# A change to a kernel

A Trainium2 kernel in raw Bass. Each change is traced through the code before it is run; then its result is given, and at the end why.

## The inputs

From the reference program:

~~~python
D_MODEL = 2048
BATCH = 1
SEQ = 512
DEPTH = 2
DEC_BATCH = 8
DEC_SEQ = 4
PAST_LEN = 2048
PAGE_SIZE = 128
N_META = 16
N_A_LAYERS = DEPTH // 2
N_B_LAYERS = DEPTH - N_A_LAYERS
GLA_HEADS = 4
GLA_KEY_DIM = D_MODEL // 2
GLA_VAL_DIM = D_MODEL
GLA_DK = GLA_KEY_DIM // GLA_HEADS
GLA_DV = GLA_VAL_DIM // GLA_HEADS
GATE_RANK = 16
GATE_LOGIT_NORM = 16.0
GLA_CHUNK = 64
GLA_IN_WIDTH = 2 * GLA_KEY_DIM + 2 * GLA_VAL_DIM + GATE_RANK
HEAD_DIM = 64
N_Q_HEADS = D_MODEL // HEAD_DIM
N_KV_HEADS = 8
GROUP = N_Q_HEADS // N_KV_HEADS
Q_WIDTH = N_Q_HEADS * HEAD_DIM
KV_WIDTH = N_KV_HEADS * HEAD_DIM
WINDOW = 128
BLOCK = 128
RMS_EPS = 1e-6
NEG_INF = -1e30
kernel_name = 'yoco_gla_swa_sink_step'
_drawn_inputs = setup_inputs
def setup_inputs(seed: int = 0) -> dict:
    key = jax.random.key(seed)
    ks = jax.random.split(key, 20)
    def nrm(k, shape, scale):
        return jax.random.normal(k, shape, jnp.float32) * scale
    win = min(WINDOW, PAST_LEN)
    return {
        'x_prompt': nrm(ks[0], (BATCH, SEQ, D_MODEL), 1.0),
        'x_sample': nrm(ks[1], (DEC_BATCH, DEC_SEQ, D_MODEL), 1.0),
        'state_gla': nrm(ks[2], (N_A_LAYERS, DEC_BATCH, GLA_HEADS, GLA_DK, GLA_DV), 1.0),
        'cache_k_win': nrm(ks[3], (DEC_BATCH, win, N_KV_HEADS, HEAD_DIM), 1.0),
        'cache_v_win': nrm(ks[4], (DEC_BATCH, win, N_KV_HEADS, HEAD_DIM), 1.0),
        'meta_tokens': nrm(ks[5], (N_META, D_MODEL), 1.0),
        'norm_a': 1.0 + nrm(ks[6], (N_A_LAYERS, D_MODEL), 0.02),
        'w_in_a': nrm(ks[7], (N_A_LAYERS, D_MODEL, GLA_IN_WIDTH), D_MODEL ** -0.5),
        'w_gk2_a': nrm(ks[8], (N_A_LAYERS, GATE_RANK, GLA_KEY_DIM), GATE_RANK ** -0.5),
        'b_gk2_a': nrm(ks[9], (N_A_LAYERS, GLA_KEY_DIM), 0.02),
        'onorm_a': 1.0 + nrm(ks[10], (N_A_LAYERS, GLA_DV), 0.02),
        'w_out_a': nrm(ks[11], (N_A_LAYERS, GLA_VAL_DIM, D_MODEL), GLA_VAL_DIM ** -0.5),
        'norm_kv': 1.0 + nrm(ks[12], (D_MODEL,), 0.02),
        'w_kv': nrm(ks[13], (D_MODEL, 2 * KV_WIDTH), D_MODEL ** -0.5),
        'norm_b': 1.0 + nrm(ks[14], (N_B_LAYERS, D_MODEL), 0.02),
        'w_in_b': nrm(ks[15], (N_B_LAYERS, D_MODEL, 2 * Q_WIDTH), D_MODEL ** -0.5),
        'sinks_b': nrm(ks[16], (N_B_LAYERS, N_Q_HEADS), 1.0),
        'w_out_b': nrm(ks[17], (N_B_LAYERS, Q_WIDTH, D_MODEL), Q_WIDTH ** -0.5),
        'norm_f': 1.0 + nrm(ks[18], (D_MODEL,), 0.02),
    }
def setup_inputs(seed=0):
    import zlib
    import numpy as np
    out = dict(_drawn_inputs(seed))
    spreads = {}
    factors = {'b_gk2_a': 6.489,
     'onorm_a': 5.239,
     'norm_kv': 2.926,
     'norm_b': 8.0,
     'sinks_b': 64.0,
     'norm_f': 8.055}
    for name, (base, spread) in spreads.items():
        noise = np.random.default_rng([zlib.crc32(name.encode()), seed]).standard_normal(out[name].shape)
        drawn = base * np.exp(spread * noise) if base else spread * noise
        out[name] = jnp.asarray(drawn.astype(out[name].dtype))
    for name, factor in factors.items():
        out[name] = (out[name] * factor).astype(out[name].dtype)
    return out
~~~

## The kernel

This version passes the check below. Parts that the changes do not touch are left out, as marked.

~~~python
import numpy as np
import concourse.bass as bass
from concourse import mybir
from contextlib import ExitStack
FP32 = mybir.dt.float32
FP16 = mybir.dt.float16
I32 = mybir.dt.int32
BF16 = mybir.dt.bfloat16
ALU = mybir.AluOpType
ACT = mybir.ActivationFunctionType
AX = mybir.AxisListType
P = 128
DM = 2048
NK = DM // P
# ... lines 15 to 18 left out
HALF = TOK // 2
LIVE = SEQ + SMP
HALF_B = LIVE // 2
NT = SEQ // P
# ... lines 23 to 31 left out
HD = 64
EPS = 1e-6
# ... lines 34 to 43 left out
KVP = OUT_A3 + NK
SWA = KVP + 8
OUT_B = SWA + 4 * KV
U_HEAD = 12
U_OUTA = U_HEAD * HEADS
U_KV = U_OUTA + NK
LOADS_KV = U_OUTA // 2 + 24
U_SWA = U_KV + 8
U_OUT = U_SWA + 4 * KV
MAGIC = 0x5F3759DF
# ... lines 54 to 56 left out
X_OA, X_KV, X_B, X_OUT = NK, 2 * NK, 3 * NK, 4 * NK
def first(x):
    return isinstance(x, int) and x == 0
def head_unit_at(h, j):
    k = j - 2
    return U_HEAD * h + j, U_HEAD // 2 * h + j // 2, USES * h + k + 1 + (0 if k < 7 else 1 if k == 7 else 2)
def kv_unit_at(j):
    return U_KV + j, LOADS_KV + j // 2, KVP + (j - 1 if j else -4)
def outa_shape(m):
    k0, tiles, base, n0 = (0, 2, OUT_A, 2 * m) if m < 8 else (8, 4, OUT_A2, 4 * (m - 8)) if m < 12 else (12, 4, OUT_A3, 4 * (m - 12))
# ... lines 67 to 71 left out
        done = OUT_A - 1 + m
    elif m < 10:
        done = OUT_A + 2 * (m - 1)
    elif m < 14:
        done = OUT_A2 + 4 * (m - 9)
    else:
        done = OUT_A3 + 4 * (m - 13)
    loads = U_OUTA // 2 + (2 * (m // 2 + 1) if m < 8 else 8 + 4 * ((m - 8) // 2 + 1)) - 1
    return U_OUTA + m, loads, done
def out_unit_at(i, j):
    return U_OUT + 4 * i + j, LOADS_KV + (U_OUT - U_KV) // 2 + 2 * i + j // 2, OUT_B + 4 * i + j - 1
# ... lines 83 to 85 left out
    parts, where, at = [], {}, 0
# ... lines 87 to 123 left out
    def __init__(self, sem, base=0):
        self.sem, self.base, self.n = sem, base, 0
# ... lines 126 to 131 left out
    def link(self, eng, ins):
        self.inc(ins)
        eng.wait_ge(self.sem, self.value)
def yoco_kernel(nc, I, OUTS):
    ctx = ExitStack()
    _, where = consts_array()
    with ctx:
        def sb(name, shape, dt=FP32):
            return ctx.enter_context(nc.sbuf_tensor(name, shape, dt))
        def sem(name):
            return ctx.enter_context(nc.semaphore(name))
        def sems(name, n):
            return [sem(f"{name}{k}") for k in range(n)]
        H = sb("H", [P, NK, TOK])
        O = sb("O", [P, NK, TOK])
        W = sb("W", [P, WR, NK, P])
        CST = sb("CST", [P, max(b for _, b in where.values())])
        ones = sb("ones", [P, P])
        RB = sb("RB", [P, TOK])
# ... lines 151 to 155 left out
        acc = sb("acc", [P, TOK])
        SCL = sb("SCL", [P, 4, 4])
# ... lines 158 to 161 left out
        out_fix = sb("out_fix", [P, 4])
# ... lines 163 to 166 left out
        ident = C("ident")
# ... lines 168 to 182 left out
        tn = junk[:, 0:3 * TOK].rearrange("p (a b) -> p a b", a=3)
        NV = take([P])
        nv_sq = take([3 * NK])
        diag = take([5, P])
# ... lines 187 to 216 left out
        xs = take([4, TOK])
        sqa = take([2, TOK])
# ... lines 219 to 223 left out
        to = take([4, TOK])
        top[0] = 0
        kdup = take([KV, TOK])
# ... lines 227 to 239 left out
        PP = [ctx.enter_context(nc.psum_tensor(f"PP{n}", [P, 2, 512], FP32)) for n in range(2)]
        BS = ctx.enter_context(nc.psum_tensor("BS", [P, 2, 512], FP32))
        B0, B1 = BS[:, 0, :], BS[:, 1, :]
        B2, B3 = [ctx.enter_context(nc.psum_tensor(f"B{n}", [P, 512], FP32)) for n in (2, 3)]
        x0T = nc.dram_tensor("x0T", (NK, P, TOK), FP32, kind="Internal").ap()
        x1T = nc.dram_tensor("x1T", (NK, P, TOK), FP32, kind="Internal").ap()
# ... lines 246 to 251 stand in the diff
        w_hi, w_ready = sem("w_hi"), sem("w_ready")
        o_summed, os_ready, os_done, os_step = sem("o_summed"), sem("os_ready"), sem("os_done"), sem("os_step")
        gs_ready, gs_done, gs_step = sem("gs_ready"), sem("gs_done"), sem("gs_step")
        t_even, t_odd = sem("t_even"), sem("t_odd")
        t_ready_x, x_hi, glr_step, gate_done = sem("t_ready_x"), sem("x_hi"), sem("glr_step"), sem("gate_done")
        wglr_in, gk2_in = sem("wglr_in"), sem("gk2_in")
        proj_done, pp_free = sem("proj_done"), sems("pp_free", 2)
        setup, sink_rows, passed, stage_step = sem("setup"), sem("sink_rows"), sem("passed"), sem("stage_step")
        vecs_done, vecs_kept = sem("vecs_done"), sem("vecs_kept")
        row_ss, rs_dve = sem("row_ss"), sem("rs_dve")
        diag_ready, bc_done, rb_ready = sem("diag_ready"), sem("bc_done"), sem("rb_ready")
        h_ready, x0_out, glr_kept = sem("h_ready"), sems("x0_out", 2), sem("glr_kept")
        th_ready, vtr_done, vn_kept = sem("th_ready"), sem("vtr_done"), sem("vn_kept")
# ... lines 265 to 278 left out
        xs_in, sq_a, acc_done, x1_out, acc_zero = (sems("xs_in", 4), sem("sq_a"), sem("acc_done"), sems("x1_out", 4),
                                                   sem("acc_zero"))
# ... lines 281 to 290 left out
        xg_ready, yt_done, y_kept, y_scaled, y_out = (sem("xg_ready"), sem("yt_done"),
                                                                sem("y_kept"), sem("y_scaled"), sem("y_out"))
        ds = bass.ds
        COLS = [slice(t * P, (t + 1) * P) for t in range(NT)] + [slice(SEQ, TOK)]
        WID = [P] * NT + [EXT]
        LIVE_COLS = COLS[0:NT] + [slice(SEQ, LIVE)]
        LIVE_WID = [P] * NT + [SMP]
        def halves(ap):
            return ap.rearrange("p (c n) -> p c n", c=2)
        def PV(k, half=HALF):
            return PP[k % 2][:, :, 0:half]
        def tile(buf, n):
            return buf[:, n, :] if isinstance(n, int) else buf[:, ds(n, 1), :].rearrange("p a n -> p (a n)")
        def bank4(b, w=P):
            return b[:, 0:4 * w].rearrange("p (a n) -> p a n", a=4)
# ... lines 306 to 318 left out
        def parts(buf, n):
            v = buf[:, n, :].bitcast(FP16)
            return v[:, 0:TOK], v[:, TOK:2 * TOK]
        def w_parts(b):
            v = W[:, 2 + b].rearrange("p k n -> p (k n)").bitcast(FP16)
            v = v.rearrange("p (s k n) -> p s k n", s=2, k=NK)
            return v[:, 0], v[:, 1]
        def unscale(j, kind=1):
            return SCL[:, j % 4, kind:kind + 1]
        def alone(eng):
            eng.sem_inc(passed, 1)
        ss_c, ms_c, lg_c, rs_c, nt_c = (small[:, 40 + 5 * k:45 + 5 * k] for k in range(5))
# ... lines 331 to 384 left out
        def _(pe):
# ... lines 386 to 396 left out
            def x_rows(t):
# ... lines 398 to 404 stand in the diff
            def block_sum(u, j, out, freed=None):
                pe.wait_ge(w_summed, u + 1)
                if freed is not None:
                    pe.wait_ge(pp_free[j % 2], freed)
                alone(pe)
                top_half = WSUM[:].bitcast(BF16)[:, 2 * (j % 2) + 1:2 * (j % 2) + 2]
                mm(out, ones[:].bitcast(BF16)[:, 1:2 * P:2], top_half, start=True, stop=True).then_inc(block_summed, 1)
# ... lines 412 to 418 left out
            mm(B3[:, 32:40], sx[0:KV, :], ident[0:KV, 0:KV], start=True, stop=True).then_inc(vecs_done, 1)
            x_rows(2)
            pe.wait_ge(vecs_kept, 2)
# ... lines 422 to 433 stand in the diff
                mm(B0[:, 0:1], ones[:], OS[:, 0:1], start=True, stop=True).then_inc(gs_done, 1)
            def low_rank():
# ... lines 436 to 450 left out
            def project(at, j, use, half, src, fresh=None, ks=(0, NK), after=None, cols=HALF):
                u = at[0]
                w_high, w_low = w_parts(j % 2)
                for k in range(*ks):
# ... lines 455 to 464 left out
                    for w, x, s_, e in ((w_high, high, k == 0, False), (w_high, low, False, False),
                                        (w_low, high, False, k == NK - 1)):
                        for c in range(2):
# ... lines 468 to 473 stand in the diff
                after = None
                if j < U_HEAD - 1 or more:
# ... lines 476 to 660 left out
            def head_step(i, h, totals=False):
                rec, proj = i is not None, h is not None
                def piece(n, parts):
                    a, b = n * (NK // parts), (n + 1) * (NK // parts)
                    if proj:
                        head_unit(h, a // NK, (a % NK, (b - 1) % NK + 1), True)
# ... lines 667 to 675 stand in the diff
                    elif rec:
# ... lines 677 to 718 left out
# ... lines 719 to 733 stand in the diff
# ... lines 734 to 822 left out
            def group_step(i, last=False):
                def piece(n, h):
                    if not last:
                        a = NK // 2 * (n % 2) + NK // 4 * h
                        group_piece(i, n // 2, a, a + NK // 4)
                    elif n < 6:
                        a = (0, 3, 6, 9, 12, 14, 16)[2 * (n % 3) + h:][:2]
                        group_piece(i, n // 3, *a)
                cache_keys(i)
                for n in range(8):
# ... lines 833 to 835 left out
                    piece(n, 1)
                    if 2 <= n < NB + 2:
# ... lines 838 to 843 stand in the diff
                group_step(i)
            group_step(KV - 1, True)
            def y_rows(i, j):
                n4 = 4 * i + j
                pe.wait_ge(xg_ready, n4 + 1)
                a, b = ((B0, B2), (B1, B3))[j % 2]
                if j >= 2 or j < 0 or not first(i):
                    pe.wait_ge(y_kept, 2 * (n4 - 1))
                for t in range(NT):
                    transpose(a[:, COLS[t]], xg[:, j % 2, COLS[t]])
                transpose(b[0:SMP, 0:P], xg[:, j % 2, SEQ:LIVE]).then_inc(yt_done, 1)
            pe.wait_ge(b_gated, (NT + GRP) * KV)
            def out_tiles(i, more=True):
                for j in range(4):
# ... lines 858 to 866 stand in the diff
            out_tiles(0)
            with pe.Fori(1, NK // 4 - 1) as i:
# ... lines 869 to 879 stand in the diff
            A = nc.scalar.activation
            act.wait_ge(setup, 1)
            for s, t in enumerate((NT, 0, 1, 2, 3)):
                n = WID[t]
                act.wait_ge(x_in[t], 16 if t < NT else 32)
                if s:
                    act.wait_ge(row_ss, s)
                A(junk[0:n, :], XR[0:n, t, :], ACT.Square, accum_out=ss_c[0:n, t:t + 1]).then_inc(row_ss, 1)
                if s == 3:
# ... lines 889 to 897 stand in the diff
                    act.wait_ge(block_summed, at[0] - 1)
# ... lines 899 to 909 stand in the diff
                unit_high(at_fn(*base, j), j)
                if not last:
                    unit_sum(at_fn(*base, j + 1), j + 1)
            def prepare_high(at_fn, base, j):
                unit_high(at_fn(*base, j), j)
            def prepare_sum(at_fn, base, j):
                unit_sum(at_fn(*base, j), j)
            def x_high(buf, src, n, base, cols=TOK):
# ... lines 918 to 936 stand in the diff
            def low_rank_high():
                act.wait_ge(gs_step, 15)
                A(lr_parts[:, 0, :, 0:RANK], wglr, ACT.Copy, scale=out_fix[:, 0:1]).then_inc(lr_kept, 1)
# ... lines 940 to 954 left out
            def head_gate(h, j):
                after = None
                if j >= 2:
                    after = gate_done, 4 * h + j - 1
                elif not first(h):
                    after = vtr_done, 4 * h
                gate(tile(O, VT * h + j), TH, j, USES * h + j + 1, after)
# ... lines 962 to 1028 left out
            def head_step(i, h, split=False):
                rec = i is not None
                if rec:
# ... lines 1032 to 1041 stand in the diff
                        elif n == 5:
                            end_decay(i)
                        elif n == 7:
                            kd_keep(i)
# ... lines 1046 to 1055 stand in the diff
                        prepare_sum(head_unit_at, (h,), 6 + t // 2)
# ... lines 1057 to 1150 left out
            def root(n):
                act.wait_ge(n_dve, n + 2)
# ... lines 1153 to 1169 stand in the diff
                    A(halves(kdup[0:HD, 2 * j, :]), PV(j)[0:HD], ACT.Copy, scale=un).then_inc(th_ready, 1)
                    A(halves(kdup[HD:P, 2 * j, :]), PV(j)[0:HD], ACT.Copy, scale=un).then_inc(th_ready, 1)
                else:
# ... lines 1173 to 1178 stand in the diff
            nc.scalar.copy(kwx[0:SMP, :], B0[0:SMP, :]).then_inc(kw_kept, 1)
# ... lines 1180 to 1213 left out
            def group_step(i, last=False):
                act.wait_ge(kct_done, i + 1)
                nc.scalar.copy(kcat[:, :, 0:P], bank4(B0)).then_inc(kcat_ready, 1)
                for n in range(8):
# ... lines 1218 to 1228 left out
                    elif n in (1, 4):
# ... lines 1230 to 1235 stand in the diff
                A(wjunk[:, 0:2 * LIVE].rearrange("p (a n) -> p a n", a=2), o, ACT.Square,
# ... lines 1237 to 1243 left out
                group_step(i)
# ... lines 1245 to 1257 stand in the diff
                      scale=GV[:, ds(G_F + 4 * i + j, 1)]).then_inc(xg_ready, 1)
# ... lines 1259 to 1270 left out
        def _(dve):
            V = nc.vector
            TT, TS, STT = V.tensor_tensor, V.tensor_scalar, V.scalar_tensor_tensor
# ... lines 1274 to 1278 left out
            def newton(y, x, tmp, tally):
                tally.link(dve, TT(tmp, y, y, ALU.mult))
                tally.link(dve, TT(tmp, tmp, x, ALU.mult))
                tally.link(dve, TS(tmp, tmp, -0.5, 1.5, ALU.mult, ALU.add))
                tally.link(dve, TT(y, y, tmp, ALU.mult))
# ... lines 1284 to 1286 left out
            def x_rows(t, banks=(0, 1, 2, 3)):
                for b in banks:
                    dve.wait_ge(proj_done, 4 * t + b + 1)
                    V.tensor_copy(O[:, 4 * b:4 * b + 4, COLS[t]], bank4(PP[b // 2][:, b % 2, :])).then_inc(pp_free[b // 2], 1)
# ... lines 1291 to 1298 left out
            def scale_of(out, total, x, half, guess, factor, tally):
                tally.link(dve, TS(x, total, factor ** -2, 1e-36, ALU.mult, ALU.max))
                tally.link(dve, TS(half.bitcast(I32), x.bitcast(I32), 1, None, ALU.logical_shift_right))
                tally.link(dve, TS(guess.bitcast(I32), half.bitcast(I32), -1, MAGIC, ALU.mult, ALU.add))
                tally.link(dve, TS(out.bitcast(I32), guess.bitcast(I32), HI_EXP, None, ALU.bitwise_and))
# ... lines 1304 to 1310 stand in the diff
            scale_of(GS[:], B3[:, 64:67], step[:, 0, :], step[:, 1, :], step[:, 2, :], X_MAX, gt)
            gt.link(dve, V.reciprocal(undo[:, 0:3, 0], GS[:]))
            for k, f in ((1, 1.0), (2, 0.5), (3, 1 / 16)):
                gt.link(dve, TS(undo[:, 0:3, k], undo[:, 0:3, 0], f, None, ALU.mult))
# ... lines 1315 to 1330 stand in the diff
                dve.wait_ge(block_summed, u + 1)
                t = Tally(w_step, 6 * u)
                x, half, guess = (step[:, k, 0:1] for k in range(3))
                scale_of(SCL[:, j % 4, 0:1], total, x, half, guess, W_MAX, t)
                t.link(dve, V.reciprocal(x, SCL[:, j % 4, 0:1]))
                t.link(dve, TS(SCL[:, j % 4, 1:4], undo[:, norm, 1:4], x, None, ALU.mult))
            def unit_low(at, j, halves_=(0, 1)):
                for c in halves_:
                    ks = slice(c * NK // 2, (c + 1) * NK // 2)
                    high, low = w_parts(j % 2)
                    dve.wait_ge(w_hi, 2 * at[0] + c + 1)
                    STT(out=low[:, ks], in0=W[:, j % 2, ks], scalar=SCL[:, j % 4, 0:1], in1=high[:, ks], op0=ALU.mult,
                        op1=ALU.subtract).then_inc(w_ready, 1)
# ... lines 1344 to 1350 stand in the diff
            def x_tile(n):
                if n >= 3:
                    dve.wait_ge(h_ready, n - 2)
# ... lines 1354 to 1371 stand in the diff
            V.memset(attx, 0.0).then_inc(setup, 1)
# ... lines 1373 to 1393 left out
            def head_gate(h, j):
                gate(tile(O, VT * h + j), TH, j, (pp_free[j % 2], 8 + 7 * h + j // 2 + 1))
# ... lines 1396 to 1597 left out
            def head_step(i, h, split=False):
                rec = i is not None
                def prepare(j, part):
                    if part == 0:
                        unit_scale(head_unit_at(h, j), j, 3 if split and j == U_HEAD else 0)
                    unit_low(head_unit_at(h, j), j, (part,))
                if rec:
                    head_top(i)
# ... lines 1606 to 1615 stand in the diff
                    if rec:
# ... lines 1617 to 1642 left out
                def prepare(m, part):
                    unit_low(outa_unit_at(m), m, (part,))
# ... lines 1645 to 1698 left out
            for m in range(12, NK):
                outa_add(m, 0)
                unit_scale(outa_unit_at(m + 1), m + 1, 3 if m < NK - 1 else 1, B2[:, 300:301])
                for nn in range(1, 4):
# ... lines 1703 to 1714 stand in the diff
            def normed(g, n, base):
                dve.wait_ge(h_ready, base + n - 3)
# ... lines 1717 to 1720 left out
            for n in range(NK + 1):
                if n < NK:
# ... lines 1723 to 1747 stand in the diff
# ... lines 1748 to 1842 left out
            def group_step(i, last=False):
# ... lines 1844 to 1847 left out
                for n in range(8):
# ... lines 1849 to 1875 left out
                    if last and n == 5:
# ... lines 1877 to 1882 stand in the diff
# ... lines 1883 to 1886 left out
            def keep_rows(i, j):
                n4 = 4 * i + j
                dve.wait_ge(yt_done, n4 + 1)
                a, b = ((B0, B2), (B1, B3))[j % 2]
                V.tensor_copy(YR[:, 0:NT, ds(n4 * P, P)], bank4(a)).then_inc(y_kept, 1)
                V.tensor_copy(YR[0:SMP, NT, ds(n4 * P, P)], b[0:SMP, 0:P]).then_inc(y_kept, 1)
# ... lines 1893 to 1896 left out
            x, half, guess = (step[:, k, 0:1] for k in range(3))
            scale_of(out_fix[:, 1:2], B2[:, 0:1], x, half, guess, W_MAX, t)
# ... lines 1899 to 1914 stand in the diff
                    dve.wait_ge(xs_in[j], 16 * (i + 1))
                    if j >= 2 or not first(i):
# ... lines 1917 to 1923 stand in the diff
                out_tiles(i)
# ... lines 1925 to 1936 left out
        def _(pool):
# ... lines 1938 to 1952 left out
            def store_state(h, s):
# ... lines 1954 to 1956 left out
                G.dma_start(dst, S0[:, s % SR, :, :]).then_inc(s0_out[s % SR], 16)
# ... lines 1958 to 1972 stand in the diff
            pool.wait_ge(x0_out[1], 48)
# ... lines 1974 to 2025 left out
            def residual(base, src, dst, half, cols):
# ... lines 2027 to 2030 left out
                def body(i, more):
                    for j in range(4):
                        n = 4 * i + j
                        pool.wait_ge(pp_free[j % 2], 8 + half + 2 * i + j // 2 + 1)
                        if more and src is not None:
                            s_ = src[ds(n + 4, 1)].rearrange("a p n -> (a p) n")
                            alone(pool)
                            G.dma_start(xs[:, j, :], s_).then_inc(xs_in[j], 16)
                        if dst is not None:
# ... lines 2040 to 2052 stand in the diff
            residual(0, None, x1T, OUT_A3 // 2, TOK)
            pool.wait_ge(rb_ready, 2)
# ... lines 2055 to 2132 left out
def kernel(**inputs):
# ... lines 2134 to 2137 left out
    for name in _INS:
        a = np.ascontiguousarray(inputs[name])
        arrays[f"in_{name}"] = a
        ins[name] = nc.dram_tensor(f"in_{name}", a.shape, mybir.dt.from_np(a.dtype), kind="ExternalInput").ap()
    table, _ = consts_array()
    arrays["in_consts"] = table
    ins["consts"] = nc.dram_tensor("in_consts", table.shape, FP32, kind="ExternalInput").ap()
# ... lines 2145 to 2148 left out
~~~

## The check

Each version is built for the chip and then run in the instruction-level simulator with its race detector on. The run must end, and the outputs must be finite and agree with the reference within bounds. A version can fail by a data race, a semaphore race, a deadlock, NaN or inf, wrong values, a read of memory that it has not written, or a refusal by the build. The simulator fills memory that was never written with NaN and refuses most reads of bytes that still belong to an earlier tile. The race detector takes semaphore waits and drains, with what follows from them, as order. Queue order serves between TensorE's matmuls and transposes, except in the row-tile case below; on another engine it does not order a compute instruction's write after an earlier compute instruction's read, whatever the distance. It also counts as data races, when nothing orders them, two engines on one PSUM bank and 32-partition quadrant, reads included; two matmuls from different row tiles of one tiling mode into one bank and quadrant; and two Pool instructions in which different Q7 cores both read or both write the same 16 partitions, the cores being counted from each operand's start partition. A wait on an engine's compute instruction covers its earlier compute instructions. Most reads of SBUF or PSUM bytes last written under another tensor's name are refused, padding included.

## Change 1, to the kernel above

~~~diff
--- before.py
+++ after.py
@@ -246,6 +246,7 @@
         cst_in, x_in, vec_in = sem("cst_in"), sems("x_in", 5), sem("vec_in")
         id_in, xe_done, xe_kept = sem("id_in"), sem("xe_done"), sem("xe_kept")
         lr_summed, lr_kept = sem("lr_summed"), sem("lr_kept")
+        pair_half = sem("pair_half")
         w_staged = sems("w_staged", 2)
         oa_summed, oa_done, oa_step = sem("oa_summed"), sem("oa_done"), sem("oa_step")
         w_summed, block_summed, w_step = sem("w_summed"), sem("block_summed"), sem("w_step")
@@ -398,7 +399,7 @@
                 pe.wait_ge(x_in[t], 16)
                 for b in range(4):
                     if t:
-                        pe.wait_ge(pp_free[b // 2], 2 * (t - 1) + 2 if t == NT - 1 else 2 * (t - 1) + b % 2 + 1)
+                        pe.wait_ge(pp_free[b // 2], 2 * (t - 1) + b % 2 + 1)
                     for n in range(4 * b, 4 * b + 4):
                         last = transpose(PP[b // 2][:, b % 2, (n % 4) * P:(n % 4 + 1) * P], XR[:, t, n * P:(n + 1) * P])
                     last.then_inc(proj_done, 1)
@@ -422,12 +423,13 @@
             pe.wait_ge(gs_ready, 2)
             mm(B3[:, 64:67], ones[:], GS[:], start=True, stop=True).then_inc(gs_done, 1)
             x_rows(3)
-            block_sum(0, 0, B2[:, 0:1])
             pe.wait_ge(xe_kept, 2)
             pe.wait_ge(diag_ready, 5)
             for t in range(NT):
                 mm(B0[:, COLS[t]], ones[:], diag[:, t, :], start=True, stop=True)
             mm(B1[:, 0:EXT], ones[0:EXT, :], diag[0:EXT, NT, 0:EXT], start=True, stop=True).then_inc(bc_done, 1)
+            block_sum(0, 0, B2[:, 100:101])
+            block_sum(1, 1, B2[:, 101:102])
             def low_rank_total():
                 pe.wait_ge(lr_summed, 1)
                 pe.wait_ge(rb_ready, 1)
@@ -468,6 +470,31 @@
                             last = mm(PP[j % 2][:, c, 0:cols], w[:, k, :], x[:, c * cols:(c + 1) * cols], start=s_, stop=e)
                 if ks[1] == NK:
                     last.then_inc(proj_done, 1)
+            LAG = 3
+            def pair(at_fn, base, half, src, fresh, total, cols=HALF):
+                uses = at_fn(*base, 0), at_fn(*base, 1)
+                for s in range(NK + LAG):
+                    if s == 4:
+                        block_sum(at_fn(*base, 2)[0], 2, total)
+                    for j in range(2):
+                        k = s - LAG * j
+                        if not 0 <= k < NK:
+                            continue
+                        if k % (NK // 2) == 0:
+                            pe.wait_ge(w_ready, 2 * uses[j][0] + 1 + 2 * k // NK)
+                        if k == 0:
+                            pe.wait_ge(pp_free[j], 8 + half)
+                        if j == 0:
+                            pe.wait_ge(h_ready, fresh + k + 1)
+                        (w_high, w_low), (high, low) = w_parts(j), parts(src, k)
+                        for w, x, s_, e in ((w_high, high, k == 0, False), (w_high, low, False, False),
+                                            (w_low, high, False, k == NK - 1)):
+                            for c in range(2):
+                                last = mm(PP[j][:, c, 0:cols], w[:, k, :], x[:, c * cols:(c + 1) * cols], start=s_, stop=e)
+                        if k == NK - 1:
+                            last.then_inc(proj_done, 1)
+                        elif j == 0 and k == NK // 2 - 1:
+                            last.then_inc(pair_half, 1)
             def use_of(j):
                 return j if j < 8 else j + 2
             def head_unit(h, j, ks, more):
@@ -667,9 +694,12 @@
                     else:
                         outa_blocks(a // NK, a % NK, (b - 1) % NK + 1)
                 for n in range(8):
-                    piece(n, 2)
-                    if first(h) and n in (1, 5, 7):
-                        (low_rank_total, low_rank, low_rank_join)[n // 3]()
+                    if not first(h) or n > 3:
+                        piece(n, 2)
+                    elif n == 0:
+                        pair(head_unit_at, (0,), 0, H, 0, B3[:, 300:301])
+                    if first(h) and n in (3, 5, 7):
+                        (low_rank_total, low_rank, low_rank_join)[n // 2 - 1]()
                     if rec and n < 7:
                         scores(i, n)
                         n == 6 and scores(i, 7)
@@ -719,15 +749,19 @@
             head_step(HEADS - 1, None)
             for m in range(12, NK):
                 outa_blocks(m, 0, NK)
+            block_sum(U_KV + 1, 1, B3[:, 300:301])
             def mean_square():
-                for c, b in enumerate((B0, B1)):
-                    last = mm(b[:, 0:HALF], ones[:], acc[:, c * HALF:(c + 1) * HALF], start=True, stop=True)
+                for q, x in enumerate((acc[:], sqa[:, 0, :], sqa[:, 1, :])):
+                    pe.wait_ge(acc_done, NK - 2) if q == 0 else pe.wait_ge(sq_a, NK - 2 + q)
+                    for c, b in enumerate((B0, B1)):
+                        last = mm(b[:, 0:HALF], ones[:], x[:, c * HALF:(c + 1) * HALF], start=(q == 0), stop=(q == 2))
                 last.then_inc(ms_done, 1)
-            pe.wait_ge(acc_done, NK)
             mean_square()
             for j in range(8):
-                project(kv_unit_at(j), j, j, KVP // 2, O, fresh=X_KV if j == 0 else None,
-                        after=(U_KV + j + 1, 8 + KVP // 2 + (j + 1) // 2))
+                if j == 0:
+                    pair(lambda n: kv_unit_at(n), (), KVP // 2, O, X_KV, B2[:, 300:301])
+                elif j > 1:
+                    project(kv_unit_at(j), j, j, KVP // 2, O, after=(U_KV + j + 1, 8 + KVP // 2 + (j + 1) // 2))
                 if j >= 5:
                     v = j - 5
                     pe.wait_ge(pp_free[v % 2], 8 + KVP // 2 + (4 + v) // 2 + 1)
@@ -838,6 +872,8 @@
                         batch_pv(i, n - 2)
                     if 1 <= n < NB + 1:
                         batch_pt(i, n - 1)
+                    if last and n == 6:
+                        block_sum(U_OUT + 1, 1, PP[1][:, 1, 300:301], 8 + OUT_B // 2)
             for j in (2, 3):
                 group_piece(-1, j, 0, NK)
             with pe.Fori(0, KV - 1) as i:
@@ -858,9 +894,13 @@
                     after = None
                     if j < 3 or more:
                         after = out_unit_at(i, j + 1)[0], 8 + OUT_B // 2 + 2 * i + (j + 1) // 2
-                    project(out_unit_at(i, j), j, j, OUT_B // 2 + 2 * i, O, X_OUT if j == 0 and first(i) else None,
-                            after=after, cols=HALF_B)
-                    if j or not first(i):
+                    if first(i) and j == 0:
+                        pair(out_unit_at, (0,), OUT_B // 2, O, X_OUT, B3[:, 300:301], HALF_B)
+                    elif not first(i) or j > 1:
+                        project(out_unit_at(i, j), j, j, OUT_B // 2 + 2 * i, O, after=after, cols=HALF_B)
+                    if not first(i) or j > 1:
+                        if first(i) and j == 2:
+                            y_rows(0, 0)
                         y_rows(i, j - 1)
             pe.wait_ge(os_ready, 1)
             mm(B2[:, 0:1], ones[:], out_fix[:, 0:1], start=True, stop=True).then_inc(os_done, 1)
@@ -869,11 +909,13 @@
                 out_tiles(i)
             out_tiles(NK // 4 - 1, False)
             y_rows(NK // 4 - 1, 3)
-            pe.wait_ge(acc_done, 2 * NK)
-            pe.wait_ge(y_kept, 2 * NK)
+            pe.wait_ge(acc_done, 2 * NK - 4)
+            pe.wait_ge(sq_a, 2 * NK)
+            pe.wait_ge(y_kept, 2 * NK - 2)
             for t in range(NT + 1):
                 n = LIVE_WID[t]
-                last = mm(B0[0:n, 2 * t:2 * t + 2], acc[:, LIVE_COLS[t]], ones[:, 0:2], start=True, stop=True)
+                for q, x in enumerate((acc[:], sqa[:, 0, :], sqa[:, 1, :])):
+                    last = mm(B0[0:n, 2 * t:2 * t + 2], x[:, LIVE_COLS[t]], ones[:, 0:2], start=(q == 0), stop=(q == 2))
             last.then_inc(ms_done, 1)
         @block.scalar
         def _(act):
@@ -889,9 +931,9 @@
                     act.wait_ge(vecs_done, 1)
                     A(SK[:], B3[:, 0:32], ACT.Copy, scale=-1.0).then_inc(vecs_kept, 1)
                     A(SKR[:], B3[:, 32:40], ACT.Copy, scale=-1.0).then_inc(vecs_kept, 1)
-            for b in (2, 3):
-                act.wait_ge(proj_done, 4 * NT - 3 + b)
-                nc.scalar.copy(O[:, 4 * b:4 * b + 4, COLS[3]], bank4(PP[1][:, b % 2, :])).then_inc(pp_free[1], 1)
+            for t, b in ((2, 2), (2, 3), (3, 0), (3, 1), (3, 2), (3, 3)):
+                act.wait_ge(proj_done, 4 * t + b + 1)
+                nc.scalar.copy(O[:, 4 * b:4 * b + 4, COLS[t]], bank4(PP[b // 2][:, b % 2, :])).then_inc(pp_free[b // 2], 1)
             def unit_sum(at, j):
                 act.wait_ge(w_staged[j % 2], 16 * (at[1] + 1))
                 if not (isinstance(at[0], int) and at[0] < 2):
@@ -899,11 +941,13 @@
                 alone(act)
                 x = W[:, j % 2].rearrange("p k n -> p (k n)")
                 A(wjunk, x, ACT.Square, accum_out=WSUM[:, j % 2:j % 2 + 1]).then_inc(w_summed, 1)
-            def unit_high(at, j):
+            def unit_high(at, j, cs=(0, 1), half=None):
                 act.wait_ge(w_step, 6 * at[0] + 4)
-                if not first(at[0]) and not (isinstance(at[0], int) and at[0] == 1):
+                if half is not None:
+                    act.wait_ge(pair_half, half)
+                elif not first(at[0]) and not (isinstance(at[0], int) and at[0] == 1):
                     act.wait_ge(proj_done, NK + at[2])
-                for c in range(2):
+                for c in cs:
                     ks = slice(c * NK // 2, (c + 1) * NK // 2)
                     A(w_parts(j % 2)[0][:, ks], W[:, j % 2, ks], ACT.Copy, scale=SCL[:, j % 4, 0:1]).then_inc(w_hi, 1)
             def prepare(at_fn, base, j, last=False):
@@ -918,19 +962,23 @@
                 act.wait_ge(t_ready_x, base - NK + n + 1)
                 A(parts(buf, n)[0][:, 0:cols], src, ACT.Copy).then_inc(x_hi, 1)
             unit_sum(head_unit_at(0, 0), 0)
+            unit_sum(head_unit_at(0, 1), 1)
             act.wait_ge(bc_done, 1)
             nc.scalar.copy(RB[:, 0:SEQ], B0[:])
             nc.scalar.copy(RB[:, SEQ:TOK], B1[:, 0:EXT]).then_inc(rb_ready, 1)
-            unit_high(head_unit_at(0, 0), 0)
+            unit_high(head_unit_at(0, 0), 0, (0,))
             for n in range(NK):
-                act.wait_ge((t_even, t_odd)[n % 2], n // 2 + 1)
+                act.wait_ge(t_even, n + 1)
                 A(parts(H, n)[0], tn[:, n % 3, :], ACT.Copy, scale=GV[:, G_A + n:G_A + n + 1]).then_inc(x_hi, 1)
-                if n == 1:
-                    unit_sum(head_unit_at(0, 1), 1)
-                if n == 10:
-                    unit_high(head_unit_at(0, 1), 1)
+                if n < 3:
+                    unit_high(head_unit_at(0, (1, 0, 1)[n]), (1, 0, 1)[n], ((0, 1, 1)[n],))
+                if n == 7:
+                    unit_sum(head_unit_at(0, 2), 2)
+                if n == 13:
+                    unit_high(head_unit_at(0, 2), 2, (0,), 1)
+            unit_sum(head_unit_at(0, 3), 3)
             act.wait_ge(wglr_in, 16)
-            act.wait_ge(w_summed, 2)
+            act.wait_ge(w_summed, 4)
             A(wjunk[:, 0:NK * RANK].rearrange("p (a b) -> p a b", a=NK), wglr, ACT.Square, accum_out=OS[:, 0:1]).then_inc(lr_summed, 1)
             act.wait_ge(lr_summed, 1)
             act.wait_ge(x0_out[0], 16)
@@ -1032,10 +1080,11 @@
                     for l in range(4):
                         level_decay(i, l)
                 for n in range(8):
-                    if n in (1, 3, 5):
+                    if n in (1, 3, 5) and not (first(h) and n < 5):
                         prepare_sum(head_unit_at, (h,), n // 2 + 2)
                     if n == 1:
                         head_gate(h, 0)
+                        first(h) and head_gate(h, 1)
                     if rec:
                         if n < 3:
                             level_decay(i, n + 4)
@@ -1046,10 +1095,10 @@
                     if n == 7:
                         prepare_sum(head_unit_at, (h,), 5)
                     if n % 2 == 0 and not (first(h) and n == 0):
-                        prepare_high(head_unit_at, (h,), n // 2 + 1)
+                        unit_high(head_unit_at(h, n // 2 + 1), n // 2 + 1, (1,) if first(h) and n == 2 else (0, 1))
                     if first(h) and n in (2, 5, 7):
                         (low_rank_high, low_rank_keep, low_rank_out)[n // 3]()
-                    if n in (3, 5, 7):
+                    if n in (3, 5, 7) and not (first(h) and n == 3):
                         head_gate(h, n // 2)
                 for t in range(NT):
                     if t % 2:
@@ -1153,17 +1202,16 @@
                 A(RB[:], acc[:], ACT.Ln).then_inc(n_act, 1)
                 act.wait_ge(n_act, n + 1)
                 A(RB[:], RB[:], ACT.Exp, scale=-0.5).then_inc(n_act, 1)
+            unit_high(kv_unit_at(1), 1)
             root(0)
             for n in range(NK):
                 x_high(O, xs[:, n % 4, :], n, X_KV)
-                if n == 9:
-                    unit_high(kv_unit_at(1), 1)
-            for j in range(8):
-                if j:
-                    unit_high(kv_unit_at(j + 1), j + 1)
-                unit_sum(kv_unit_at(j + 2), j + 2)
-                for n in (2 * j, 2 * j + 1):
-                    x_high(H, xs[:, n % 4, :], n, X_B)
+                if n == 4:
+                    unit_sum(kv_unit_at(2), 2)
+                if n == 13:
+                    unit_high(kv_unit_at(2), 2, (0,), 2)
+            unit_sum(kv_unit_at(3), 3)
+            def kv_keep(j):
                 act.wait_ge(proj_done, NK + KVP + j + 1)
                 if j < 4:
                     un = unscale(j)[0:HD]
@@ -1173,6 +1221,17 @@
                     if j >= 6:
                         act.wait_ge(vtr_done, 4 * HEADS + j - 5)
                     A(halves(THb[:, j % 2, :]), PV(j), ACT.Copy, scale=unscale(j)).then_inc(pp_free[j % 2], 1)
+            kv_keep(0)
+            unit_high(kv_unit_at(2), 2, (1,))
+            kv_keep(1)
+            for j in range(8):
+                if j > 1:
+                    unit_high(kv_unit_at(j + 1), j + 1)
+                    unit_sum(kv_unit_at(j + 2), j + 2)
+                for n in (2 * j, 2 * j + 1):
+                    x_high(H, xs[:, n % 4, :], n, X_B)
+                if j > 1:
+                    kv_keep(j)
             act.wait_ge(kw_done, 1)
             nc.scalar.copy(kwin, B2[:]).then_inc(kw_kept, 1)
             act.wait_ge(kw_done, 2)
@@ -1230,6 +1289,8 @@
                         group_sum(i, n // 3 + 2)
                     elif n in (2, 5):
                         group_gate(i, n // 3)
+                    elif n == 6:
+                        unit_high(out_unit_at(0, 1), 1)
                 act.wait_ge(b_gated, (NT + GRP) * (i + 1))
                 act.wait_ge(w_summed, U_SWA + 4 * i + 8 if not last else U_OUT + 2)
                 o = O[:, ds(2 * i, 2), 0:LIVE]
@@ -1245,13 +1306,19 @@
             group_step(KV - 1, True)
             for n in range(NK):
                 x_high(O, to[:, n % 4, 0:LIVE], n, X_OUT, LIVE)
+                if n == 4:
+                    unit_sum(out_unit_at(0, 2), 2)
+                if n == 13:
+                    unit_high(out_unit_at(0, 2), 2, (0,), 3)
+            unit_sum(out_unit_at(0, 3), 3)
+            unit_high(out_unit_at(0, 2), 2, (1,))
             def out_tiles(i, more=True):
                 for j in range(4):
-                    if j < 3 or more:
+                    if not (first(i) and j < 2) and (j < 3 or more):
                         prepare(out_unit_at, (i,), j + 1, last=not more and j == 2)
                     act.wait_ge(pp_free[j % 2], 8 + OUT_B // 2 + 2 * i + j // 2 + 1)
                     if j >= 2 or not first(i):
-                        act.wait_ge(acc_done, NK + 4 * i + j - 1)
+                        act.wait_ge(acc_done, NK - 2 + 4 * i + j - 1)
                         act.wait_ge(yt_done, 4 * i + j - 1)
                     A(sqa[:, j % 2, 0:LIVE], x2[:, j % 2, 0:LIVE], ACT.Square).then_inc(sq_a, 1)
                     A(xg[:, j % 2, 0:LIVE], x2[:, j % 2, 0:LIVE], ACT.Copy,
@@ -1304,7 +1371,16 @@
             gt = Tally(gs_ready)
             gt.link(dve, TT(nv_sq, GV[:, 0:3 * NK], GV[:, 0:3 * NK], ALU.mult))
             gt.link(dve, V.tensor_reduce(GS[:], nv_sq.rearrange("p (a n) -> p a n", a=3), AX.X, ALU.add))
-            x_rows(2)
+            x_rows(2, (0, 1))
+            dve.wait_ge(row_ss, NT + 1)
+            c.link(dve, TS(ms_c, ss_c, 1.0 / DM, EPS, ALU.mult, ALU.add))
+            c.link(dve, TS(nt_c.bitcast(I32), ms_c.bitcast(I32), 1, None, ALU.logical_shift_right))
+            c.link(dve, TS(rs_c.bitcast(I32), nt_c.bitcast(I32), -1, MAGIC, ALU.mult, ALU.add))
+            for _ in range(3):
+                newton(rs_c, ms_c, nt_c, c)
+            dve.wait_ge(id_in, 16)
+            for t in range(NT + 1):
+                TS(diag[:, t, :], ident, rs_c[:, t:t + 1], None, ALU.mult).then_inc(diag_ready, 1)
             dve.wait_ge(vecs_kept, 2)
             dve.wait_ge(gs_done, 1)
             gt = Tally(gs_step)
@@ -1315,16 +1391,6 @@
             gt.link(dve, TT(GV[:, 0:3 * NK].rearrange("p (a n) -> p a n", a=3), GV[:, 0:3 * NK].rearrange(
                 "p (a n) -> p a n", a=3), GS[:].unsqueeze(2).broadcast_to([P, 3, NK]), ALU.mult))
             c.link(dve, TS(GV[:, G_O:G_O + VT], GV[:, G_O:G_O + VT], 0.5, None, ALU.mult))
-            x_rows(3, (0, 1))
-            dve.wait_ge(row_ss, NT + 1)
-            c.link(dve, TS(ms_c, ss_c, 1.0 / DM, EPS, ALU.mult, ALU.add))
-            c.link(dve, TS(nt_c.bitcast(I32), ms_c.bitcast(I32), 1, None, ALU.logical_shift_right))
-            c.link(dve, TS(rs_c.bitcast(I32), nt_c.bitcast(I32), -1, MAGIC, ALU.mult, ALU.add))
-            for _ in range(3):
-                newton(rs_c, ms_c, nt_c, c)
-            dve.wait_ge(id_in, 16)
-            for t in range(NT + 1):
-                TS(diag[:, t, :], ident, rs_c[:, t:t + 1], None, ALU.mult).then_inc(diag_ready, 1)
             def unit_scale(at, j, norm, total=None):
                 u = at[0]
                 total = PP[j % 2][:, 1, 300:301] if total is None else total
@@ -1344,7 +1410,8 @@
             def x_low(buf, src, n, base, cols=TOK):
                 dve.wait_ge(x_hi, base + n + 1)
                 TT(parts(buf, n)[1][:, 0:cols], src, parts(buf, n)[0][:, 0:cols], ALU.subtract).then_inc(h_ready, 1)
-            unit_scale(head_unit_at(0, 0), 0, 0, B2[:, 0:1])
+            for j in range(2):
+                unit_scale(head_unit_at(0, j), j, 0, B2[:, 100 + j:101 + j])
             for b in range(2):
                 dve.wait_ge(pp_free[b], 8)
             dve.wait_ge(rb_ready, 1)
@@ -1354,18 +1421,18 @@
                 TT(tn[:, n % 3, :], O[:, n, :], RB[:], ALU.mult).then_inc(t_even, 1)
             x_tile(0)
             unit_low(head_unit_at(0, 0), 0, (0,))
+            x_tile(1)
             for n in range(NK):
-                if n + 1 < NK and n % 2:
+                if 0 < n < NK - 1:
                     x_tile(n + 1)
                 dve.wait_ge(x_hi, n + 1)
                 STT(out=parts(H, n)[1], in0=tn[:, n % 3, :], scalar=GV[:, G_A + n:G_A + n + 1], in1=parts(H, n)[0], op0=ALU.mult,
                     op1=ALU.subtract).then_inc(h_ready, 1)
-                if n == 4:
-                    unit_low(head_unit_at(0, 0), 0, (1,))
-                if n == 8:
-                    unit_scale(head_unit_at(0, 1), 1, 0)
-                if n in (13, 15):
-                    unit_low(head_unit_at(0, 1), 1, (n // 2 - 6,))
+                if n in (1, 4, 7):
+                    unit_low(head_unit_at(0, (1, 0, 1)[n // 3]), (1, 0, 1)[n // 3], ((0, 1, 1)[n // 3],))
+                if n == 11:
+                    unit_scale(head_unit_at(0, 2), 2, 0, B3[:, 300:301])
+            unit_low(head_unit_at(0, 2), 2, (0,))
             dve.wait_ge(cst_in, 16)
             dve.wait_ge(h_ready, NK)
             V.memset(att[:, :, :].rearrange("p t n -> p (t n)"), 0.0)
@@ -1606,10 +1673,12 @@
                 for n in range(8):
                     if rec:
                         head_scores(i, n)
-                    if not (first(h) and n < 2):
+                    if not (first(h) and n < 4):
                         prepare(n // 2 + 1, n % 2)
-                    if first(h) and n in (2, 4):
-                        (low_rank_scale, low_rank_low)[n // 2 - 1]()
+                    elif n == 1:
+                        prepare(2, 1)
+                    if first(h) and n in (3, 4):
+                        (low_rank_scale, low_rank_low)[n - 3]()
                     if n % 2:
                         head_gate(h, n // 2)
                 for t in range(NT):
@@ -1703,12 +1772,14 @@
                     if nn < 3:
                         unit_low(outa_unit_at(m + 1), m + 1, (nn - 1,))
                     outa_add(m, nn)
+            unit_scale(kv_unit_at(1), 1, 1, B3[:, 300:301])
             dve.wait_ge(state_out, 16 * HEADS)
             dve.wait_ge(ms_done, 1)
             cn = Tally(n_dve)
             for c_, b in enumerate((B0, B1)):
                 cn.link(dve, TS(acc[:, c_ * HALF:(c_ + 1) * HALF], b[:, 0:HALF], 1.0 / DM, EPS, ALU.mult, ALU.add))
             cr = Tally(rs_dve, c.value)
+            unit_low(kv_unit_at(1), 1, (0,))
             dve.wait_ge(n_act, 2)
             newton(RB[:], acc[:], x2[:, 0, :], cr)
             V.tensor_copy(small[:, 66:67], eps_c).then_inc(rb_ready, 1)
@@ -1723,25 +1794,31 @@
                     normed(G_KV, n, X_KV)
                 if n:
                     x_low(O, xs[:, (n - 1) % 4, :], n - 1, X_KV)
-                if n == 8:
-                    unit_scale(kv_unit_at(1), 1, 1)
-                if n in (11, 13):
-                    unit_low(kv_unit_at(1), 1, (n // 2 - 5,))
+                if n == 5:
+                    unit_low(kv_unit_at(1), 1, (1,))
+                if n == 10:
+                    unit_scale(kv_unit_at(2), 2, 1, B2[:, 300:301])
+            unit_low(kv_unit_at(2), 2, (0,))
+            def kv_keep(j):
+                dve.wait_ge(th_ready, 2 * j + 2)
+                un = unscale(j)[HD:P]
+                TS(halves(kdup[0:HD, 2 * j + 1, :]), PV(j)[HD:P], un, None, ALU.mult)
+                TS(halves(kdup[HD:P, 2 * j + 1, :]), PV(j)[HD:P], un, None, ALU.mult).then_inc(pp_free[j % 2], 1)
+            kv_keep(0)
+            unit_low(kv_unit_at(2), 2, (1,))
+            kv_keep(1)
             for q in range(4):
                 dve.wait_ge(x1_out[q], 4 * 16)
             for j in range(8):
-                if j:
+                if j > 1:
                     unit_scale(kv_unit_at(j + 1), j + 1, 1 if j < 7 else 2)
                     unit_low(kv_unit_at(j + 1), j + 1)
                 for n in (2 * j, 2 * j + 1):
                     normed(G_B, n, X_B)
                 for n in (2 * j, 2 * j + 1):
                     x_low(H, xs[:, n % 4, :], n, X_B)
-                if j < 4:
-                    dve.wait_ge(th_ready, 2 * j + 2)
-                    un = unscale(j)[HD:P]
-                    TS(halves(kdup[0:HD, 2 * j + 1, :]), PV(j)[HD:P], un, None, ALU.mult)
-                    TS(halves(kdup[HD:P, 2 * j + 1, :]), PV(j)[HD:P], un, None, ALU.mult).then_inc(pp_free[j % 2], 1)
+                if 1 < j < 4:
+                    kv_keep(j)
                 elif j > 4:
                     v_keep(4 * HEADS, j - 5, Wn, Wx)
             dve.wait_ge(h_ready, X_OUT)
@@ -1877,6 +1954,9 @@
                         unit_gate(i, 1)
                         for k in range(3):
                             batch_late(i, k)
+                    if last and n == 7:
+                        unit_scale(out_unit_at(0, 1), 1, 2)
+                        unit_low(out_unit_at(0, 1), 1, (0,))
             for j in (2, 3):
                 group_scale(-1, j + 1)
                 for part in range(2):
@@ -1899,16 +1979,21 @@
             t.link(dve, V.reciprocal(out_fix[:, 2:3], out_fix[:, 1:2]))
             t.link(dve, TS(undo[:, 0, 1:4], undo[:, 0, 1:4], 0.0, out_fix[:, 2:3], ALU.mult, ALU.add))
             t.link(dve, TT(out_fix[:, 3:4], out_fix[:, 2:3], GS[:, 2:3], ALU.mult))
-            t.link(dve, TS(SCL[:, 0, 1:4], SCL[:, 0, 1:4], out_fix[:, 3:4], None, ALU.mult))
+            t.link(dve, TS(SCL[:, 0:2, 1:4], SCL[:, 0:2, 1:4], out_fix[:, 3:4], None, ALU.mult))
             for n in range(NK + 1):
                 if n < NK:
                     dve.wait_ge(h_ready, X_OUT + n - 3)
                     TS(to[:, n % 4, 0:LIVE], O[:, n, 0:LIVE], out_fix[:, 1:2], None, ALU.mult).then_inc(t_ready_x, 1)
                 if n:
                     x_low(O, to[:, (n - 1) % 4, 0:LIVE], n - 1, X_OUT, LIVE)
+                if n == 5:
+                    unit_low(out_unit_at(0, 1), 1, (1,))
+                if n == 10:
+                    unit_scale(out_unit_at(0, 2), 2, 0, B3[:, 300:301])
+            unit_low(out_unit_at(0, 2), 2, (0,))
             def out_tiles(i, more=True):
                 for j in range(4):
-                    if j < 3 or more:
+                    if not (first(i) and j < 2) and (j < 3 or more):
                         unit_scale(out_unit_at(i, j + 1), j + 1, 0)
                         unit_low(out_unit_at(i, j + 1), j + 1)
                     dve.wait_ge(proj_done, NK + OUT_B + 4 * i + j + 1)
@@ -1917,7 +2002,11 @@
                         dve.wait_ge(xg_ready, 4 * i + j - 1)
                     STT(out=halves(x2[:, j % 2, 0:LIVE]), in0=PV(j, HALF_B), scalar=unscale(j), in1=halves(xs[:, j, 0:LIVE]),
                         op0=ALU.mult, op1=ALU.add).then_inc(pp_free[j % 2], 1)
-                    if j or not first(i):
+                    if first(i) and j == 0:
+                        unit_low(out_unit_at(0, 2), 2, (1,))
+                    if not first(i) or j > 1:
+                        if first(i) and j == 2:
+                            keep_rows(0, 0)
                         keep_rows(i, j - 1)
             out_tiles(0)
             with dve.Fori(1, NK // 4 - 1) as i:
@@ -1958,15 +2047,9 @@
             for b in range(2):
                 pool.wait_ge(pp_free[b], 8)
             pool.wait_ge(xe_kept, 2)
-            pool.wait_ge(rb_ready, 1)
-            for n in range(1, NK, 2):
-                if n >= 3:
-                    pool.wait_ge(h_ready, n - 2)
-                G.tensor_tensor(tn[:, n % 3, :], O[:, n, :], RB[:], ALU.mult).then_inc(t_odd, 1)
-                if n % 4 == 3:
-                    m = n // 4
-                    alone(pool)
-                    G.dma_start(x0T[4 * m:4 * m + 4].rearrange("n p t -> p n t"), O[:, 4 * m:4 * m + 4, :]).then_inc(x0_out[m and 1], 16)
+            for m in range(NK // 4):
+                alone(pool)
+                G.dma_start(x0T[4 * m:4 * m + 4].rearrange("n p t -> p n t"), O[:, 4 * m:4 * m + 4, :]).then_inc(x0_out[m and 1], 16)
             for s in range(SR):
                 load_state(0, s)
             pool.wait_ge(x0_out[0], 16)
@@ -2040,13 +2123,16 @@
                             d_ = dst[ds(n, 1)].rearrange("a p n -> (a p) n") if more else dst[n]
                             alone(pool)
                             G.dma_start(d_, tile(H, n)).then_inc(x1_out[j], 16)
+                        if not more and j >= 2:
+                            continue
                         pool.wait_ge(sq_a, base + n + 1)
+                        done = base * (NK - 2) // NK + n
                         if j or not more or base:
-                            pool.wait_ge(acc_done, base + n) if not (isinstance(n, int) and base + n == 0) else None
+                            pool.wait_ge(acc_done, done) if not (isinstance(n, int) and done == 0) else None
                         else:
                             pool.wait_ge(acc_zero, 1)
                         G.tensor_tensor(acc[:, 0:cols], acc[:, 0:cols], sqa[:, j % 2, 0:cols], ALU.add).then_inc(acc_done, 1)
-                    pool.wait_ge(acc_done, base + 4 * i + 4)
+                    pool.wait_ge(acc_done, base * (NK - 2) // NK + 4 * i + (4 if more else 2))
                 with pool.Fori(0, NK // 4 - 1) as i:
                     body(i, True)
                 body(NK // 4 - 1, False)
~~~

### Trace

1. Hunks in order.
 - New semaphore `pair_half`.
 - PE `x_rows`: one `pp_free` formula for all t.
 - PE: `block_sum(0,0)` moves after `bc_done`, now into B2[:,100]; `block_sum(1,1)` into B2[:,101].
 - PE `pair`: units 0 and 1 interleaved with lag 3, with `block_sum` of unit 2 at s=4.
 - `head_step`: pair at n=0 of head 0, low-rank pieces at n=3,5,7.
 - `mean_square` sums acc plus both sqa slots. KV and out phases use `pair`; `y_rows` is delayed.
 - ACT: copies of x_rows (2,2),(2,3),(3,0..3); `unit_high` by halves; preparation of units 1, 2, 3 earlier; `kv_keep`; `acc_done` counts less 2.
 - DVE: rs/diag earlier, all `tn` on DVE, unit scales and lows moved, `kv_keep`, `SCL[:,0:2]` rescale.
 - Pool: `tn` multiply removed, x0T stores unthrottled, last two adds of each residual skipped.

2. `x_rows` evacuation. PE needs `pp_free[b//2]` >= 2(t-1)+b%2+1. DVE does x_rows(0), (1) presumably, then (2,(0,1)); ACT does (2,2),(2,3),(3,0..3). pp_free[0]: t=2 from DVE, then t=3 from ACT. pp_free[1]: t=0,1 from DVE, t=2 from ACT. Can different engines' increments be confused? For PP[0], t=3 bank 0 waits 5. DVE's t=2 b=0 is increment 5. For bank 1, 6. ACT's t=3 copies wait `proj_done` 13, after PE waited 5, so ACT's 7th could come before DVE's 6th? At proj_done 13 only bank 0 of t=3 is written, after 5; the DVE copy of bank 1 (increment 6) may still run. ACT's copy of bank 0 would raise the count to 6 early, meeting PE's wait of 6 for bank 1 of t=3. Queue order: between 13 and PE's wait, ACT waits `proj_done` 4*3+0+1=13 and copies PP[0] bank 0, incrementing pp_free[0]. PE next waits `pp_free[0]` >= 6 for b=1. The sixth increment can be DVE's copy of t=2 b=1 or ACT's copy of t=3 b=0. DVE's copy waits proj_done 10, on its queue right after t=2 b=0. Nothing printed makes ACT's copy follow DVE's b=1 copy, unless ACT's earlier work does.

3. Question: is ACT ordered behind DVE's t=2 b=1 copy? ACT's list runs (2,2),(2,3) first, on proj_done 11 and 12; these come from PE, whose t=2 banks 2 and 3 wait `pp_free[1]` 3 and 4, DVE's t=1 copies. Those precede DVE's t=2 copies. Between x_rows(2) and x_rows(3), PE waits `vecs_kept` 2 (ACT) and `gs_ready` 2. `gs_ready` is linked by DVE before `x_rows(2, (0, 1))`. So PE's b=0 of t=3 waits only 5, i.e. DVE's first copy. No order reaches DVE's second copy. In the previous version DVE did t=3 banks 0,1, so each `pp_free[0]` increment came from one engine in order.

4. Same for pp_free[1]: t=0,1 by DVE (counts 1..4), t=2 by ACT (5,6). PE's t=2 b=2 waits 3, b=3 waits 4. ACT's (2,2) waits proj_done 11, which follows PE's wait of 3, DVE's t=1 b=2 copy. ACT's increment can arrive before DVE's t=1 b=3 copy, so 4 at PE can be met by ACT's (2,2). Then PE writes PP[1] bank 1 while DVE still reads it. In the old code ACT first appeared on `pp_free[1]` at t=3, where PE's wait was `2 * (t - 1) + 2 if t == NT - 1`, that is 6 for both banks: t=3, b=2 waited for all six DVE increments. That special case existed for exactly this handover of engines, and it is removed in the diff while the handover moves to t=2 for PP[1] and t=3 for PP[0].

5. Is the PP[1] case closed by some other order? ACT's (2,2) copy follows its Square loop; at s==3 it waits `vecs_done` 1, set by PE's `mm(B3[:, 32:40]...)` ahead of `x_rows(2)`. That gives PE order after its own t=1 waits only (pp_free[1] 1 and 2). DVE's program between x_rows(1) and x_rows(2) is partly unseen, as is the order of x_rows(0) and (1). DVE does wait proj_done 8 for t=1 b=3, but nothing shown makes ACT or PE wait for that copy except the count 4. The PE wait on `gs_ready` stands after `x_rows(2)`.

6. Timing versus semaphore analysis: in time DVE copies b=3 of t=1 probably finish while PE transposes four tiles for (2,2) and ACT copies 512 columns, so the run may not show wrong data. The check's race detector, however, takes a wait that different increments can meet as a semaphore race. The count 4 can be reached by {DVE t=1 b=2, ACT (2,2)} as well as by {DVE t=1 b=2, DVE t=1 b=3}.

7. `pair` counts. Unit 0 and 1 `w_hi`: ACT issues (0,c0) before n=0; then n=0: (1,c0); n=1: (0,c1); n=2: (1,c1). `unit_low` for unit 0 half 1 waits w_hi 2, unit 1 half 0 waits 3. Issue order raises: 1 = u0c0, 2 = u1c0, 3 = u0c1, 4 = u1c1. DVE's list is n=1: `(1, 0, 1)[0]` with half `(0,1,1)[0]`: unit 1 half 0 waits 2*1+0+1=3; n=4: unit 0 half 1 waits 2; n=7: unit 1 half 1 waits 4. Unit 1 half 0 waiting 3 covers u1c0; unit 0 half 1 waits 2 but needs u0c1, the third. DVE had already waited 3 at n=1 in program order, so u0c1 is covered. No deadlock: ACT's u0c1 needs x_hi n=1, fed by x_tile(1), issued earlier than DVE's wait at n=1.

8. `w_ready` counts: order u0h0=1, u1h0=2, u0h1=3, u1h1=4. PE in `pair`: j=0,k=0 waits 1; j=1,k=0 at s=3 waits 2*1+1=3; j=0,k=8 at s=8 waits 2; j=1,k=8 at s=11 waits 4. The 3 covers u1h0 and u0h1, and comes before s=8. Consistent, single-engine increments.

9. `pair_half` for unit 2: ACT waits 1 at n=13, writing w_parts(0) first half; pair half 1 comes at PE s=7, needing h_ready 8. DVE reaches n=7 without that. `proj_done` bypassed only for half 0; half 1 at n==2 of head_step waits proj_done. Fine. unit 2 `block_sum` writes B3[:,300], summed after ACT's n==7. Scale total read by DVE n=11 waits `block_summed` 3. PE order s=4 after h_ready 5. No cycle.

10. acc sums: residual base 0 does 14 adds; the last two stay in sqa, and PE's waits `acc_done` 14, `sq_a` 15 and 16 match. Second residual base 16: done = 14+n, total 28 = 2*NK-4. `y_kept` 30 before the last sum writes B0: y_kept counts two per n4, so 30 covers n4=14, which read B0; n4=15 is in B1 and B3. Closed.

11. Pool x0T stores read O after `pp_free[b]` 8 and `xe_kept`, all eight increments; sound. `SCL[:, 0:2, 1:4]` covers units 0 and 1, and unit 1's scale precedes it on DVE.

12. Weighing. The counts in the pairs close. The riskiest change is the evacuation split: one semaphore now raised by DVE and ACT with no order between DVE's last copy and ACT's first, while the wait that closed this handover was removed. It is met very early. Forecast: a semaphore race on `pp_free`. Forecast: a semaphore race on `pp_free`; the accompanying hazard of PE overwriting a bank still read would be reported after or with it.

Verdict before the run: it fails with a semaphore race (chance of passing: 12 in 100).

### Result

The version failed with a semaphore race.

~~~text
SemaphoreRace: Activation (I-10840) increments semaphore 140:pp_free1 from 4 to 5 and is not ordered after PE (I-571)'s wait for it >= 4, which can be met by DVE (I-12757) (incremented it to 4) and also by this update: on hardware the wait may pass after either.
~~~

## Trying a fix

Step 4 found it: I-12757 is DVE's fourth `pp_free1` increment, I-571 PE's wait for 4, I-10840 ACT's (2, 2) copy. ACT must follow DVE's last increment, on `pp_free[0]` also (step 2). Unit 1's preparation likewise lacks order on bank B2 and on `wjunk`.

~~~diff
--- before.py
+++ after.py
@@ -933,4 +933,6 @@
                     A(SKR[:], B3[:, 32:40], ACT.Copy, scale=-1.0).then_inc(vecs_kept, 1)
             for t, b in ((2, 2), (2, 3), (3, 0), (3, 1), (3, 2), (3, 3)):
+                if b % 2 == 0:
+                    act.wait_ge(pp_free[b // 2], 2 * t)
                 act.wait_ge(proj_done, 4 * t + b + 1)
                 nc.scalar.copy(O[:, 4 * b:4 * b + 4, COLS[t]], bank4(PP[b // 2][:, b % 2, :])).then_inc(pp_free[b // 2], 1)
@@ -963,4 +965,5 @@
                 A(parts(buf, n)[0][:, 0:cols], src, ACT.Copy).then_inc(x_hi, 1)
             unit_sum(head_unit_at(0, 0), 0)
+            act.wait_ge(w_summed, 1)
             unit_sum(head_unit_at(0, 1), 1)
             act.wait_ge(bc_done, 1)
@@ -1412,4 +1415,5 @@
                 TT(parts(buf, n)[1][:, 0:cols], src, parts(buf, n)[0][:, 0:cols], ALU.subtract).then_inc(h_ready, 1)
             for j in range(2):
+                dve.wait_ge(block_summed, 2)
                 unit_scale(head_unit_at(0, j), j, 0, B2[:, 100 + j:101 + j])
             for b in range(2):
~~~

ACT waits for 4 on `pp_free[1]` and 6 on `pp_free[0]`, so its increments follow those that PE counts. DVE reads B2 only after both block sums, and the second Square follows the first. No awaited producer depends on the waiter, so no deadlock is expected. The main risk is another fault in the moved low-rank, KV or output parts, some of whose lines are left out. Chance of passing: 62 in 100.

The patched version failed with a data race.

~~~text
RaceCondition: Single-core race (core 0)
READ(W) without proper synchronization with prior op WRITE(W) that updates w_staged0 to 32, but this READ only waited on w_staged0 >= 16. The prior op is SDMA packets on HWDGE queue of SP (qSPDynamicHW) engines 0,1,2,3,4,5,6,7,8,9,10,11,12,13,14,15 (#11 on engine 0).
Prior Instruction I-67 :  SP DMACopy out=[dt.float32@W_set:[[8192, 128], [128, 16], [1, 128]]] in=[dt.float32@in_w_in_a_set+4352:[[6160, 128], [788480, 16], [1, 128]]] queue=qSPDynamicHW mode=Copy oob_is_err=True cce_op=AluOpType.bypass single_packet=False ant_dge_precooked=True  update:S[w_staged0]+=16
[cut]
~~~

### A second try, on top of the first

The run no longer shows the `pp_free1` race: the first fault is gone and one that it hid shows. I-67, an SP load, writes W slot 0 and raises `w_staged0` to 32; a read that waited only for 16 belongs to unit 0. The message is cut before the reader. With the change, DVE's `w_ready` order is unit 0 first half, unit 1 first half, unit 0 second half. A count of 2 therefore arrives before `unit_low` of unit 0's second half has read `W[:, 0]`. SP's left-out loader likely takes count 2 as unit 0 finished, as the old order allowed. The index tuples at `n in (1, 4, 7)` set this off; ACT's tuples match them. Both must list unit 0's second half before unit 1's first, which also agrees with `2 * at[0] + c + 1`.

~~~diff
--- before.py
+++ after.py
@@ -975,5 +975,5 @@
                 A(parts(H, n)[0], tn[:, n % 3, :], ACT.Copy, scale=GV[:, G_A + n:G_A + n + 1]).then_inc(x_hi, 1)
                 if n < 3:
-                    unit_high(head_unit_at(0, (1, 0, 1)[n]), (1, 0, 1)[n], ((0, 1, 1)[n],))
+                    unit_high(head_unit_at(0, (0, 1, 1)[n]), (0, 1, 1)[n], ((1, 0, 1)[n],))
                 if n == 7:
                     unit_sum(head_unit_at(0, 2), 2)
@@ -1434,5 +1434,5 @@
                     op1=ALU.subtract).then_inc(h_ready, 1)
                 if n in (1, 4, 7):
-                    unit_low(head_unit_at(0, (1, 0, 1)[n // 3]), (1, 0, 1)[n // 3], ((0, 1, 1)[n // 3],))
+                    unit_low(head_unit_at(0, (0, 1, 1)[n // 3]), (0, 1, 1)[n // 3], ((1, 0, 1)[n // 3],))
                 if n == 11:
                     unit_scale(head_unit_at(0, 2), 2, 0, B3[:, 300:301])
~~~

Count 2 of `w_ready` again follows both reads of unit 0, and counts 3 and 4 mark unit 1, as `pair` expects. DVE's step n=4 needs nothing from PE, so PE's wait for 3 cannot close a cycle. The later pairs already issue their halves in unit order. A further hidden fault in the low-rank, KV or output parts remains the main risk. Chance of passing: 66 in 100.

The patched version passed the check.

The pass shows that the two patches together remove both faults; the patched version was not run on a chip. The B2 and `wjunk` waits were untested alone, so no fault there is proven. ACT's wait for 6 on `pp_free[1]` at (3, 2) is met by its own copies. "needs nothing from PE" is false: unit 1's scale needs PE's `block_summed` 2, raised before `pair`. SP's loader was guessed. Unit 1's first half now follows unit 0's second.

## Why change 1 failed

The first rule is in the message: an increment that a wait for a count did not count, but that can also meet it in place of one that it counted, must be ordered after that wait, or after the increments that the wait counted. ACT's first increment of `pp_free[1]` was ordered after neither. Before the change ACT joined `pp_free[1]` only at t=3, where `2 * (t - 1) + 2 if t == NT - 1` made PE wait for 6, all of DVE's increments.

The second fault has a rule of its own: `w_ready` names a half of a unit only through the order in which DVE raises it, and a slot of `W` may be loaded again only after its last read. Before the change `unit_low` finished unit 0 before it began unit 1. The trace recounted PE's waits, which held for either order, but not the loader's, whose lines are left out; the second run agrees with a loader that takes count 2 as unit 0 read.

A chip is exposed to both. If PE's wait passes early, PE overwrites a PP[1] bank that DVE still reads; the Trainium skill's page "PSUM — Partial Sum Buffer" says that such overlap raises `PSUM_COLLISION` and gives wrong data. A load that lands early gives unit 0 the weights of a later unit. Timing may hide either.

The trace in hindsight. The forecast was right on the first fault. Step 4 decided it, with the correct values 3, 4 and `proj_done` 11; step 5 rightly found no other order, though part of DVE's program is left out. The twin of steps 2 and 3, `pp_free[0]` at 6, is not named by the message; the patched version orders it too.

The trace missed the second fault. Step 8 lists the new order of `w_ready` correctly, but its "Consistent" holds only for PE's waits, and so does step 12's "The counts in the pairs close": the loader that refills `W` reads the same counts.

One false count: step 9's "PE order s=4 after h_ready 5". `block_sum` stands before that trip's `h_ready` wait, so only 4, from s=3, has been met; nothing rests on it. Step 6's timing guess is untested.

To carry over. When an evacuation copy moves to another engine that raises the same counting semaphore, recount every wait near the handover and check that each increment of the new engine that a wait does not count is ordered after that wait, or after the old engine's increments that the wait counts. When one engine's increments are reordered, recount every waiter, the loader that reuses the buffer included.
